# A change to a kernel

A Trainium2 kernel in Tile. Each change is traced through the code before it is run; then its result is given, and at the end why.

## The inputs

From the reference program:

~~~python
D_MODEL = 1024
BATCH = 1
SEQ = 2048
DEPTH = 1
HEAD_DIM = 64
FOX_HEADS = 8
SB_HEADS = 4
POOL_GROUPS = 4
POOL_WINDOWS = (2, 4, 8, 16)
POOL_GROUP_DIM = 64
FOX_W = FOX_HEADS * HEAD_DIM
SB_W = SB_HEADS * HEAD_DIM
POOL_W = POOL_GROUPS * POOL_GROUP_DIM
D_MIX = FOX_W + POOL_W + SB_W
Q_BLOCK = 128
EPS = 1e-6
NEG = -1e30
IN_SPLITS = (
    FOX_W, FOX_W, FOX_W, FOX_W,
    FOX_HEADS,
    POOL_W, POOL_W,
    SB_W, SB_W, SB_W, SB_W,
)
D_IN = sum(IN_SPLITS)
kernel_name = "hybrid_fox_pool_stickbreak_parallel_heads"
_drawn_inputs = setup_inputs
def setup_inputs(seed: int = 0) -> dict:
    key = jax.random.key(seed)
    ks = jax.random.split(key, 10)
    x = jax.random.normal(ks[0], (BATCH, SEQ, D_MODEL), jnp.float32)
    norm_g = 1.0 + 0.02 * jax.random.normal(ks[1], (DEPTH, D_MODEL), jnp.float32)
    w_in = jax.random.normal(ks[2], (DEPTH, D_MODEL, D_IN), jnp.float32) * D_MODEL ** -0.5
    b_f = jax.random.uniform(ks[3], (DEPTH, FOX_HEADS), jnp.float32, 1.0, 4.0)
    q_norm_g = 1.0 + 0.02 * jax.random.normal(ks[4], (DEPTH, HEAD_DIM), jnp.float32)
    k_norm_g = 1.0 + 0.02 * jax.random.normal(ks[5], (DEPTH, HEAD_DIM), jnp.float32)
    w_pool = jax.random.normal(ks[6], (DEPTH, POOL_GROUPS, POOL_GROUP_DIM, POOL_GROUP_DIM), jnp.float32) * POOL_GROUP_DIM ** -0.5
    pool_scale = 1.0 + 0.02 * jax.random.normal(ks[7], (DEPTH, POOL_W), jnp.float32)
    w_out = jax.random.normal(ks[8], (DEPTH, D_MIX, D_MODEL), jnp.float32) * D_MIX ** -0.5
    return {"x": x, "norm_g": norm_g, "w_in": w_in, "b_f": b_f, "q_norm_g": q_norm_g,
            "k_norm_g": k_norm_g, "w_pool": w_pool, "pool_scale": pool_scale, "w_out": w_out}
def setup_inputs(seed=0):
    import zlib
    import numpy as np
    out = dict(_drawn_inputs(seed))
    spreads = {}
    factors = {'norm_g': 5.034, 'q_norm_g': 8.0, 'k_norm_g': 8.0, 'pool_scale': 8.0}
    for name, (base, spread) in spreads.items():
        noise = np.random.default_rng([zlib.crc32(name.encode()), seed]).standard_normal(out[name].shape)
        drawn = base * np.exp(spread * noise) if base else spread * noise
        out[name] = __import__('jax').numpy.asarray(drawn.astype(out[name].dtype))
    for name, factor in factors.items():
        out[name] = (out[name] * factor).astype(out[name].dtype)
    return out
~~~

## The kernel

This version passes the check below. Parts that the changes do not touch are left out, as marked.

~~~python
import math
from contextlib import ExitStack, nullcontext
import concourse.bass as bass
import concourse.tile as tile
from concourse import mybir
from concourse._compat import with_exitstack
from concourse.masks import make_identity
F32 = mybir.dt.float32
F16 = mybir.dt.float16
BF16 = mybir.dt.bfloat16
AF = mybir.ActivationFunctionType
ALU = mybir.AluOpType
AX = mybir.AxisListType
PSUM = bass.MemoryType.PSUM
DRAM = bass.MemoryType.DRAM
P = 128
KT = 8
D = 1024
HD = 64
NH = 4
EPS = 1e-06
HS = 1024.0
WS = 32768.0
QS = 4096.0
PS = 16384.0
BS = 1024.0
NEG = -2.0 ** 120
LB = 5
SPD = 6
KPD = 2
MXD = 0
GTD = 0
BAL = 1
GR4 = 0
GR2 = 1
QSB = 2
SWE = 'vv'
KCE = 'v'
SCD = 5
M5 = 2
FE = 's'
OMS = 'g'
WLO = 'v'
XLO = 'v'
HSQ = 0
HAT = 0
HPV = 0
MAN = 0
HSC = 0
HFI = 0
HNM = 0
HGT = 0
HLG = 0
HLW = 0
HSP = 0
PJ = 4
SPB = 'sp'
RW = 13
CUN = 8
LEAD = 10
DEPTH = 3
TB = 4
PB = 5
FHIA = 'sv'
FHIB = 'ssv'
FLO = 'gg'
SHI = 'v'
SLO = 'gg'
SA = 'vvvg'
LX = 3
PAT = [5, 7, 9, 10, 11, 12, 12, 12, 13, 14, 14, 14, 15, 15, 15, 15]
XTRA = 29
LEAD0 = 19
LEADS = {0: 21, 1: 10, 2: 10, 3: 11, 4: 10, 5: 10, 6: 10, 7: 6, 8: 6, 9: 9, 10: 16, 11: 12, 12: 16, 13: 17, 14: 23, 15: 19, 16: 16, 17: 14, 18: 10, 19: 21, 20: 18, 21: 10, 22: 7, 23: 8, 24: 9, 25: 8, 26: 21, 27: 15, 28: 14, 29: 23, 30: 18, 31: 27, 32: 24, 33: 23, 34: 12, 35: 12, 36: 9, 37: 10, 38: 5, 39: 0, 40: 0, 41: 3, 42: 13, 43: 8, 44: 4, 45: 6, 46: 9}
VB = 5
GB = 1
XD = 9
HQ = 'yyyyyyyy'
HF = 3
OG = 'g'
OGN = 0
LAH = (1, 1, 1, 3, 2)
XB = 2
HPX = (0, 0, 0, 0, 0)
QB4 = 'y'
QW = 'y'
QPARK = 's'
QLX = 's'
QGAT = 'y'
QCD = 'g'
QSPR = 'y'
QMIX = 'y'
QOL = 'y'
QOR = 'y'
QOUT = 'y'
PN = 8
MN = 0
ML = 0
OA = 0
IA = (15,)
IB = (0, 15)
IS = (0, 15)
IO = (0,)
# ... lines 104 to 110 left out
PBK = 4
CU0 = 2
LTA = (16, 16, 20)
LTB = (16, 16, 20)
LTS = (10, 10, 10)
KB = 5
QB = 1
QNB = 1
QTB = 3
WINDOWS = (2, 4, 8, 16)
@with_exitstack
def hybrid(ctx: ExitStack, tc, xN, w_in, w_pT, w_out, ng, b_f, qg, kg, w_pool, p_scale, bands, out):
    nc = tc.nc
    v, s, g, t, sy = nc.vector, nc.scalar, nc.gpsimd, nc.tensor, nc.sync
    S = xN.shape[0]
    NT = S // P
    CH = min(1024, S)
    const = ctx.enter_context(tc.tile_pool(name="const", bufs=1))
    wpl = ctx.enter_context(tc.tile_pool(name="wpl", bufs=KT))
    big = ctx.enter_context(tc.tile_pool(name="big", bufs=1))
    xp = ctx.enter_context(tc.tile_pool(name="xp", bufs=2))
    at = ctx.enter_context(tc.tile_pool(name="at", bufs=2))
    sm = ctx.enter_context(tc.tile_pool(name="sm", bufs=3))
    pj = ctx.enter_context(tc.tile_pool(name="pj", bufs=PJ, space=PSUM))
    ps = ctx.enter_context(tc.tile_pool(name="ps", bufs=2, space=PSUM))
    po = ctx.enter_context(tc.tile_pool(name="po", bufs=8 - 4 - PJ, space=PSUM)) if PJ < 4 else pj
    ot = "o" if PJ < 4 else "pj"
    def first(n):
        return tc.high_priority(offset=n) if n else nullcontext()
    def pick(pattern, k):
        return {"v": v, "g": g, "s": s}[pattern[k % len(pattern)]]
    def dq(k):
        return {"y": sy, "s": s, "g": g}[k]
    waiting = []
    def later(k, fn):
        if k:
            waiting.append([k, fn])
        else:
            fn()
    def tick(k=1):
        for w_ in waiting:
            w_[0] -= k
        due = [w_ for w_ in waiting if w_[0] <= 0]
        waiting[:] = [w_ for w_ in waiting if w_[0] > 0]
        for _, fn in due:
            fn()
    dr = ctx.enter_context(tc.tile_pool(name="dr", bufs=1, space=DRAM))
    mix = [dr.tile([P, D], F32, name=f"mix{j}", tag=f"mix{j}") for j in range(NT)]
    gat = [dr.tile([P, D], F32, name=f"gat{j}", tag=f"gat{j}") for j in range(NT)]
    xTd = [dr.tile([P, 2, KT, P], F16, name=f"xTd{j}", tag=f"xTd{j}") for j in range(NT)]
    cd = [dr.tile([8, P], F32, name=f"cd{j}", tag=f"cd{j}") for j in range(NT)]
    s.preload_act_table_set("natural_log_exp_and_others")
    ident = const.tile([P, P], F32, name="ident")
    make_identity(nc, ident)
    ones = const.tile([P, P], F32, name="ones")
    g.memset(ones, 1.0)
    tri = const.tile([P, P], F32, name="tri")
    g.affine_select(tri, ones, [[-1, P]], ALU.is_ge, 0.0, base=0, channel_multiplier=1)
    id16 = const.tile([P, P], BF16, name="id16")
    g.tensor_copy(id16, ident)
    zero = at.tile([P, P], BF16, name="zero", tag="oa")
    g.memset(zero, 0.0)
    cmask = const.tile([P, P], BF16, name="cmask")
    g.affine_select(cmask, zero, [[1, P]], ALU.is_ge, NEG, base=0, channel_multiplier=-1)
    ngt = const.tile([P, KT], F32, name="ngt")
    bft = const.tile([P, 8], F32, name="bft")
    qgt = const.tile([P, HD], F32, name="qgt")
    kgt = const.tile([P, HD], F32, name="kgt")
    gain = const.tile([P, HD], F32, name="gain")
    gmax = const.tile([P, 1], F32, name="gmax")
    ginv = const.tile([P, 1], F32, name="ginv")
    c1 = const.tile([P, 1], F32, name="c1")
    c1i = const.tile([P, 1], F32, name="c1i")
    def gains():
        v.tensor_tensor(gain, qgt, kgt, ALU.mult)
        v.tensor_reduce(gmax, gain, AX.X, ALU.max, apply_absolute_value=True)
        v.tensor_scalar(gmax, gmax, 1e-20, None, ALU.max, ALU.bypass)
        v.reciprocal(ginv, gmax)
        v.tensor_scalar(gain, gain, ginv[:, 0:1], None, ALU.mult, ALU.bypass)
        v.tensor_scalar(c1, gmax, 1.0 / (8.0 * QS * QS), None, ALU.mult, ALU.bypass)
        v.reciprocal(c1i, c1)
    tiny = const.tile([P, 1], F32, name="tiny")
    g.memset(tiny, 1e-30)
    nsum = const.tile([P, 8], F32, name="nsum")
    g.memset(nsum, 0.0)
    def rsqrt(y, a, n, tag):
        l_ = sm.tile([P, n], F32, name=f"l_{tag}", tag=f"rs{n}")
        s.activation(l_, a, AF.Ln)
        s.activation(y, l_, AF.Exp, scale=-0.5)
        q_ = sm.tile([P, n], F32, name=f"q_{tag}", tag=f"rs{n}")
        v.tensor_tensor(q_, y, y, ALU.mult)
        v.tensor_tensor(q_, q_, a, ALU.mult)
        v.tensor_scalar(q_, q_, -0.5, 1.5, ALU.mult, ALU.add)
        v.tensor_tensor(y, y, q_, ALU.mult)
    class Weights:
        def __init__(self, name, src, c0, widths, gains):
            self.name, self.src, self.c0, self.widths, self.gains = name, src, c0, widths, gains
            self.n = sum(widths)
            self.fa = const.tile([P, KT * len(widths)], F32, name=f"fa{name}")
            self.nf = KT * len(widths)
        def raw(self, kt, a, what):
            c = self.c0 + sum(self.widths[:a])
            wr = xp.tile([P, self.widths[a]], F32, name=f"{what}{self.name}_{kt}_{a}", tag="raw", bufs=LX)
            dq(QW).dma_start(wr, self.src[kt * P:(kt + 1) * P, c:c + self.widths[a]])
            return wr
        def measure(self, kt):
            for a, n in enumerate(self.widths):
                wr = self.raw(kt, a, "wm")
                junk = at.tile([P, n], BF16, name=f"jk{self.name}_{kt}_{a}", tag="pp", bufs=PB)
                acc = self.fa[:, a * KT + kt:a * KT + kt + 1]
                s.activation(junk, wr, AF.Square, scale=ngt[:, kt:kt + 1] if self.gains else 1.0, accum_out=acc)
        def scale(self):
            nm = self.name
            fs = sm.tile([P, 2], F32, name=f"fs{nm}", tag="fs", bufs=1)
            g.memset(fs, 0.0)
            v.tensor_reduce(fs[:, 0:1], self.fa[:, 0:self.nf], AX.X, ALU.add)
            pb = ps.tile([P, 1024], F32, name=f"pb{nm}", tag="sp") if SPB == "sp" else pj.tile([P, 512], F32, name=f"pb{nm}", tag="pj") if SPB == "pj" else po.tile([P, 512], F32, name=f"pb{nm}", tag=ot)
            t.matmul(pb[:, 0:2], ones, fs, start=True, stop=True)
            sw = const.tile([P, 1], F32, name=f"sw{nm}")
            s.activation(sw, pb[:, 0:1], AF.Ln, bias=tiny[:, 0:1])
            s.activation(sw, sw, AF.Exp, scale=-0.5)
            v.tensor_scalar(sw, sw, WS, None, ALU.mult, ALU.bypass)
            iw = const.tile([P, 1], F32, name=f"iw{nm}")
            v.reciprocal(iw, sw)
            ks = const.tile([P, KT], F32, name=f"ks{nm}")
# ... lines 236 to 254 left out
        def slots(self, kt, a):
            if a:
                return const.tile([P, 2, self.widths[a]], F16, name=f"w{self.name}_{kt}_{a}")
            return wpl.tile([P, 2, self.widths[a]], F16, name=f"w{self.name}_{kt}", tag="w")
        def fetch(self, kt):
            n = self.widths[0]
            if kt == 0:
                self.held = big.tile([P, KT, n], F32, name="held", tag="aux")
                self.heldf = sm.tile([P, KT, self.widths[1]], F32, name="heldf", tag="heldf", bufs=1)
                s.dma_start(self.heldf, self.src[:, self.c0 + n:self.c0 + self.n].rearrange("(k p) c -> p k c", p=P))
                self.raw = lambda kt, a, what: self.heldf[:, kt] if a else self.held[:, kt]
            sy.dma_start(self.held[:, kt], self.src[kt * P:(kt + 1) * P, self.c0:self.c0 + n])
        def weigh(self, kt, eng):
            held = self.held[:, kt]
            junk = at.tile([P, self.widths[0]], BF16, name=f"jh_{kt}", tag="L", bufs=LB) if eng is s else at.tile([P, self.widths[0]], BF16, name=f"jh_{kt}", tag="pp", bufs=PB)
            acc = self.fa[:, kt:kt + 1]
            if eng is s:
                s.activation(junk, held, AF.Square, scale=ngt[:, kt:kt + 1], accum_out=acc)
            else:
                v.tensor_tensor_reduce(junk, held, held, self.g2[:, kt:kt + 1], 0.0, ALU.mult, ALU.add, acc)
        def weigh_few(self):
            self.g2 = sm.tile([P, KT], F32, name="g2", tag="g2", bufs=1)
            v.tensor_tensor(self.g2, ngt, ngt, ALU.mult)
            jf = at.tile([P, KT, 8], F32, name="jf", tag="oa")
            v.tensor_tensor(jf, self.heldf, ngt.unsqueeze(2).broadcast_to([P, KT, 8]), ALU.mult)
            v.tensor_tensor(jf, jf, jf, ALU.mult)
            v.tensor_reduce(self.fa[:, KT:KT + 1], jf, AX.XY, ALU.add)
    def project(psum, x, w, a, c0, n):
        for kt in range(KT):
            wt = w.w[kt][a]
            for i, (xa, wa) in enumerate(((0, 0), (0, 1), (1, 0))):
                t.matmul(psum, x[:, xa, kt, :], wt[:, wa, c0:c0 + n], start=(kt == 0 and i == 0), stop=(kt == KT - 1 and i == 2))
            yield
    def project_few(psum, x, w):
        for kt in range(KT):
            wt = w.w[kt][1]
            n = w.widths[1]
            t.matmul(psum[:, 0:2 * n], x[:, 0, kt, :], wt, start=kt == 0, stop=False)
            t.matmul(psum[:, 0:n], x[:, 1, kt, :], wt[:, 0, :], start=False, stop=kt == KT - 1)
            yield
    def together(gens):
        for kt in range(KT):
            for gen in gens:
                next(gen)
                yield
    def pairs16(hi, lo, src, scale, eng=v):
        s.activation(hi, src, AF.Copy, scale=scale)
        eng.scalar_tensor_tensor(lo, src, scale, hi, ALU.mult, ALU.subtract)
    def rows_of(j):
        xn = xp.tile([P, D], F32, name=f"xn{j}", tag="raw", bufs=LX)
        sy.dma_start(xn, xN[j * P:(j + 1) * P, :])
        return xn
    def squares(j, xn):
        junk = at.tile([P, D], BF16, name=f"xj{j}", tag="pp", bufs=PB)
        ssq = sm.tile([P, 1], F32, name=f"ssq{j}", tag="ssq")
        s.activation(junk, xn, AF.Square, accum_out=ssq)
        return ssq
    def unit_of(j, ssq):
        v.tensor_scalar(ssq, ssq, 1.0 / D, EPS, ALU.mult, ALU.add)
        r = sm.tile([P, 1], F32, name=f"r{j}", tag="r")
        rsqrt(r, ssq, 1, f"x{j}")
        v.tensor_scalar(r, r, HS, None, ALU.mult, ALU.bypass)
        return r
    def make_x(j, rows=None):
        if rows is None:
            xn = rows_of(j)
            rows = xn, unit_of(j, squares(j, xn))
        xn, r = rows
        return transpose_rows(xn, r, f"x{j}", j)
    def transpose_rows(src, scale, tag, park=None):
        pp = at.tile([P, 2 * D], F16, name=f"pp{tag}", tag="pp", bufs=PB)
        pairs16(pp[:, 0:D], pp[:, D:2 * D], src, scale[:, 0:1], pick(XLO, park or 0))
        x = xp.tile([P, 2, KT, P], F16, name=f"xT{tag}", tag="xT", bufs=XB)
        sy.dma_start_transpose(x.rearrange("p a k t -> p (a k) t"), pp)
        if park is not None:
            keep_x(park, x)
        return x
    def keep_x(j, x):
        later(KPD, lambda: dq(QPARK).dma_start(xTd[j], x))
    def load_x(j, ph):
        x = xp.tile([P, 2, KT, P], F16, name=f"xT{ph}{j}", tag="xT", bufs=XB)
        dq(QLX).dma_start(x, xTd[j])
        return x
    def chunks(base):
        if S - base <= CH:
            return [(base, S)]
        cut = (base + (512 if base % 512 == 0 else 0)) // 512 * 512 + 512 if not BAL else (S - 512 if base >= S - 1536 else S - CH)
        cut = S - CH if not BAL else cut
        return [(base, cut), (cut, S)]
    def scores(h, qT, Kc, c0, c1_, tag, mask):
        sp = ps.tile([P, 1024], F32, name=f"sp{tag}", tag="sp")
        off = c0 % 512
        b = c0
        while b < c1_:
            e = min(c1_, (b // 512 + 1) * 512)
            m_ = mask and b == c0
            for a in range(2):
                t.matmul(sp[:, b - c0 + off:e - c0 + off], qT[:, a * NH + h, :], Kc[b // 512][:, h, b % 512:b % 512 + e - b], start=(a == 0), stop=(a == 1 and not m_))
            if m_:
                t.matmul(sp[:, off:off + P], id16, cmask, start=False, stop=True)
            b = e
        return sp[:, off:off + c1_ - c0]
    def group(n):
        return 4 if n <= GR4 * P else 2 if n <= GR2 * P else 1
    shared = {}
    def split_t(p32, n, tag, h, all_, hi_eng, lo_eng):
        G = group(all_)
        k = h % G
        if k == 0:
            shared["pp"] = at.tile([P, 2 * CH], F16, name=f"pp{tag}", tag="pp", bufs=PB)
            shared["tt"] = at.tile([P, 2 * CH // P, P], F16, name=f"tt{tag}", tag="tt", bufs=TB)
        if G == 1:
            pp, tt = shared.pop("pp"), shared.pop("tt")
        else:
            pp, tt = shared["pp"], shared["tt"]
        o_ = 2 * n * k
        hi, lo = pp[:, o_:o_ + n], pp[:, o_ + n:o_ + 2 * n]
        if hi_eng is s:
            s.copy(hi, p32)
        else:
            hi_eng.tensor_copy(hi, p32)
        lo_eng.tensor_tensor(lo, p32, hi, ALU.subtract)
        if k == G - 1:
            sy.dma_start_transpose(tt[:, :2 * n * G // P, :], pp[:, :2 * n * G])
        return tt[:, o_ // P:(o_ + 2 * n) // P]
    def pv(o, h, parts, Vc):
        first = True
        for n_, (c0, c1_, tt) in enumerate(parts):
            nb = (c1_ - c0) // P
            for b in range(nb):
                jj = c0 // P + b
                vt = Vc[jj // 4][:, jj % 4, h, :]
                last = n_ == len(parts) - 1 and b == nb - 1
                t.matmul(o[:, 0:P], tt[:, b, :], vt, start=first, stop=False)
                t.matmul(o[:, 0:HD], tt[:, nb + b, :], vt[:, 0:HD], start=False, stop=last)
                first = False
    def heads(ap):
        return ap.rearrange("p (h d) -> p h d", h=NH)
    placed, spread_, mixed = set(), set(), set()
    def stacks(tag, j, qsrc, ksrc, sc, Kc):
        st = at.tile([P, 2, NH, P], F16, name=f"st{tag}", tag="qs", bufs=QSB)
        pairs16(st[:, 0, :, 0:HD], st[:, 0, :, HD:P], heads(ksrc), sc)
        pairs16(st[:, 1, :, 0:HD], st[:, 1, :, HD:P], heads(qsrc), sc)
        qT = at.tile([P, 2 * NH, P], F16, name=f"qT{tag}", tag="qT", bufs=QTB)
        if j % 4 == 3:
            Kc[j // 4] = big.tile([P, NH, 512], F16, name=f"K{tag}", tag="K", bufs=KB)
        o_ = (j % 4) * P
        sy.dma_start_transpose(qT, st.rearrange("p a h d -> p (a h d)"))
        def place():
            pick(KCE, 0).tensor_copy(Kc[j // 4][:, :, o_:o_ + P], qT[:, 0:NH])
            for k in range(2):
                pick(SWE, k).tensor_copy(qT[k * HD:k * HD + HD, 0:NH], qT[HD - k * HD:P - k * HD, NH:2 * NH])
            placed.add(tag)
        later(SCD, place)
        return qT
    def values(ph, i, j, Vc, src):
        if i % 4 == 0:
            Vc[j // 4] = big.tile([P, 4, NH, P], F16, name=f"V{ph}_{i}", tag="V", bufs=VB)
        vt = Vc[j // 4][:, j % 4, :, :]
        pairs16(vt[:, :, 0:HD], vt[:, :, HD:P], heads(src), 1.0 / WS)
    ring = [0]
    def keep_gate(ph, i, j, src, iw, c):
        if ph == "p" or ph == "s" and i > 2:
            gt = phases[3].spare(ring[0] % 7)
            ring[0] += 1
        else:
            gt = at.tile([P, 256], F32, name=f"gt{ph}_{i}", tag="gt", bufs=GB)
        with first(HGT):
            s.activation(gt, src, AF.Copy, scale=iw[:, 0:1])
        later(GTD, lambda: dq(QGAT).dma_start(gat[j][:, c:c + 256], gt))
    class Fox:
        def __init__(self, ph, w, cols):
            self.ph, self.w, self.cols = ph, w, cols
            self.first = ph == "a"
            self.col = 0 if self.first else 256
            self.Vc = {}
            self.ctx = {}
            self.late = []
        def start(self):
            ph = self.ph
            self.Kc = {}
            iw = self.w.iw
            if not self.first:
                self.room()
            self.i2 = const.tile([P, 1], F32, name=f"i2{ph}")
            v.tensor_scalar(self.i2, iw, iw[:, 0:1], 1.0 / HD, ALU.mult, ALU.mult)
            self.iq = const.tile([P, 1], F32, name=f"iq{ph}")
            v.tensor_scalar(self.iq, iw, QS, None, ALU.mult, ALU.bypass)
            self.iv = const.tile([P, 1], F32, name=f"iv{ph}")
            v.tensor_scalar(self.iv, iw, WS, None, ALU.mult, ALU.bypass)
        def room(self):
            self.negc = big.tile([P, NH, S], F32, name=f"negc{self.ph}", tag="aux")
        def x(self, i):
            j = NT - 1 - i
            return make_x(j) if self.first else load_x(j, self.ph)
        def forget(self, i, j, x, cff):
            pf = pj.tile([P, 512], F32, name=f"pf{i}", tag="pj")
            for _ in project_few(pf, x, self.w):
                pass
            return pf, self.logs(i, pf)
        def logs(self, i, pf, scale=None):
            u = sm.tile([P, 8], F32, name=f"u{i}", tag="u")
# ... lines 457 to 461 left out
            e = sm.tile([P, 8], F32, name=f"e{i}", tag="e")
            s.activation(e, u, AF.Abs)
            s.activation(e, e, AF.Exp, scale=-1.0)
            w1 = sm.tile([P, 8], F32, name=f"w1{i}", tag="w1")
            v.tensor_scalar(w1, e, 1.0, None, ALU.add, ALU.bypass)
            lw = sm.tile([P, 8], F32, name=f"lw{i}", tag="lw")
# ... lines 468 to 471 left out
            nl = sm.tile([P, 8], F32, name=f"nl{i}", tag="nl")
# ... lines 473 to 475 left out
        def cumulate(self, i, j, pf, nl):
            t.matmul(pf[:, 64:72], tri, nl, start=True, stop=False)
            t.matmul(pf[:, 64:72], ones, nsum, start=False, stop=True)
            v.tensor_tensor(nsum, nsum, nl, ALU.add)
            cn = sm.tile([P, 8], F32, name=f"cn{i}", tag="cn")
            v.tensor_copy(cn, pf[:, 64:72])
            return pf, cn
        def rows(self, i, j, pf, cn):
            t.transpose(pf[0:8, 128:256], cn, ident)
            cr = sm.tile([8, P], F32, name=f"cr{i}", tag="cr")
            v.tensor_copy(cr, pf[0:8, 128:256])
            dq(QCD).dma_start(cd[j], cr)
        def begin(self, xn):
            self.pf0 = po.tile([P, 512], F32, name="pf0", tag=ot)
            self.both = ps.tile([P, 1024], F32, name="pqkv0", tag="sp")
            xt = ps.tile([P, 1024], F32, name="xt0", tag="sp")
            for kt in range(KT):
                t.transpose(xt[:, kt * P:(kt + 1) * P], xn[:, kt * P:(kt + 1) * P], ident)
            self.xg = at.tile([P, KT, P], F32, name="xg0", tag="tt", bufs=TB)
            v.tensor_tensor(self.xg, xt.rearrange("p (k b) -> p k b", k=KT), ngt.unsqueeze(2).broadcast_to([P, KT, P]), ALU.mult)
        def direct(self, kt):
            w = self.w
            edge = dict(start=kt == 0, stop=kt == KT - 1)
            t.matmul(self.pf0[:, 0:8], self.xg[:, kt], w.heldf[:, kt], **edge)
            for c in (0, 512):
                t.matmul(self.both[:, c:c + 512], self.xg[:, kt], w.held[:, kt, c:c + 512], **edge)
        def opened(self, r):
            j = NT - 1
            rr = sm.tile([P, 1], F32, name="r0", tag="r0", bufs=1)
            v.tensor_scalar(rr, r, 1.0 / HS, None, ALU.mult, ALU.bypass)
            f0 = sm.tile([P, 1], F32, name="f0", tag="f0", bufs=1)
            v.tensor_scalar(f0, r, self.w.sw[:, 0:1], None, ALU.mult, ALU.bypass)
            self.qkv0 = at.tile([P, 1024], F32, name="qkv0", tag="L", bufs=LB)
# ... lines 509 to 524 left out
        def second(self, x):
            w = self.w
            self.pf1 = pj.tile([P, 512], F32, name="pf1", tag="pj")
            self.both1 = ps.tile([P, 1024], F32, name="pqkv1", tag="sp")
            gens = [project_few(self.pf1, x, w)]
            gens += [project(self.both1[:, c:c + 512], x, w, 0, c, 512) for c in (0, 512)]
            for kt in range(KT):
                for gen in gens:
                    next(gen)
                yield
        def seconded(self):
            pqk, pvg = self.both1[:, 0:512], self.both1[:, 512:1024]
            nl = self.logs(1, self.pf1)
            self.late.append((self.pf1, nl, 1))
            self.normed(1, NT - 2, pqk)
            values(self.ph, 1, NT - 2, self.Vc, pvg[:, 0:256])
            keep_gate(self.ph, 1, NT - 2, pvg[:, 256:512], self.w.iw, 0)
        def belated(self, n):
            for k, (pf, nl, i) in enumerate(self.late):
                if n == CU0 + 2 * k:
                    self.pfc = self.cumulate(i, NT - 1 - i, pf, nl)
                elif n == CU0 + 2 * k + 1:
                    self.rows(i, NT - 1 - i, *self.pfc)
                    self.spread(NT - 1 - i)
                    if k == 1:
                        self.late = []
        def spread(self, j):
            h0 = 0 if self.first else NH
            blk = slice(j * P, (j + 1) * P)
            negc = self.negc
            def send():
                dq(QSPR).dma_start(negc[:, :, blk], cd[j][h0:h0 + NH, :].partition_broadcast(P))
                spread_.add(f"{self.ph}_{NT - 1 - j}")
            later(SPD, send)
        def proj(self, i, x):
            ph, w = self.ph, self.w
            j = NT - 1 - i
            cq, cv, cff = self.cols
            h0 = 0 if self.first else NH
            if self.first and i < 2:
                for _ in range(16):
                    yield
                return
            pqk = pj.tile([P, 512], F32, name=f"pqk{ph}_{i}", tag="pj")
            if i in (IA if self.first else IB):
                pvg = pj.tile([P, 512], F32, name=f"pvg{ph}_{i}", tag="pj")
                if cff is not None:
                    pf, nl = self.forget(i, j, x, cff)
                n = 0
                for _ in together([project(pqk, x, w, 0, cq, 512), project(pvg, x, w, 0, cv, 512)]):
                    n += 1
                    if n == 12 and cff is not None:
                        pf, cn = self.cumulate(i, j, pf, nl)
                    elif n == 15 and cff is not None:
                        self.rows(i, j, pf, cn)
                    yield
                self.normed(i, j, pqk)
                self.spread(j)
                values(ph, i, j, self.Vc, pvg[:, 0:256])
                keep_gate(ph, i, j, pvg[:, 256:512], w.iw, h0 * HD)
                return
            if cff is not None:
                with first(HLG):
                    pf, nl = self.forget(i, j, x, cff)
            n = 0
            for _ in project(pqk, x, w, 0, cq, 512):
                n += 1
                self.belated(n)
                if cff is not None:
                    if n == CUN:
                        pf, cn = self.cumulate(i, j, pf, nl)
                    elif n == RW:
                        self.rows(i, j, pf, cn)
                yield
            self.normed(i, j, pqk)
            pvg = pj.tile([P, 512], F32, name=f"pvg{ph}_{i}", tag="pj")
            for _ in project(pvg, x, w, 0, cv, 512):
                n += 1
                if n == RW and cff is not None:
                    self.rows(i, j, pf, cn)
                yield
            self.spread(j)
            values(ph, i, j, self.Vc, pvg[:, 0:256])
            keep_gate(ph, i, j, pvg[:, 256:512], w.iw, h0 * HD)
        def normed(self, i, j, pqk):
            for _ in self.stages(i, j, pqk):
                pass
        def stages(self, i, j, pqk):
            ph = self.ph
            qn = at.tile([P, 512], F32, name=f"qn{ph}_{i}", tag="qn", bufs=QNB)
            s.activation(qn, pqk, AF.Square)
            ss = sm.tile([P, 8], F32, name=f"ss{ph}_{i}", tag="ss")
            yield
            v.tensor_reduce(ss, qn.rearrange("p (h d) -> p h d", d=HD), AX.X, ALU.add)
            v.tensor_scalar(ss, ss, self.i2[:, 0:1], EPS, ALU.mult, ALU.add)
            f = sm.tile([P, 8], F32, name=f"f{ph}_{i}", tag="f")
            rsqrt(f, ss, 8, f"qk{ph}_{i}")
            yield
            v.tensor_scalar(f, f, self.iq[:, 0:1], None, ALU.mult, ALU.bypass)
            v.tensor_tensor(qn.rearrange("p (h d) -> p h d", d=HD), pqk.rearrange("p (h d) -> p h d", d=HD),
                            f.unsqueeze(2).broadcast_to([P, 2 * NH, HD]), ALU.mult)
            g.tensor_tensor(heads(qn[:, 256:512]), heads(qn[:, 256:512]), gain.unsqueeze(1).broadcast_to([P, NH, HD]), ALU.mult)
            yield
            self.ctx[i] = stacks(f"{ph}_{i}", j, qn[:, 0:256], qn[:, 256:512], 1.0, self.Kc)
        def qk(self, i, h):
            ph, negc = self.ph, self.negc
            j = NT - 1 - i
            qT = self.ctx[i]
            cs = list(chunks(j * P))
            n_ = len(cs)
            mm = sm.tile([P, 2], F32, name=f"mm{ph}_{i}_{h}", tag="mm")
            ls = []
            for a, (c0, c1_) in enumerate(cs):
                tag = f"{ph}_{i}_{h}_{a}"
                sp = scores(h, qT, self.Kc, c0, c1_, tag, a == 0)
                lt = at.tile([P, CH], F32, name=f"L{tag}", tag="L", bufs=LB)
                lt = lt[:, :c1_ - c0]
                with first(HSP):
                    v.tensor_tensor_reduce(lt, sp, negc[:, h, c0:c1_], c1[:, 0:1], 4 * NEG if a == 0 else mm[:, a - 1:a],
                                           ALU.add, ALU.max, mm[:, a:a + 1])
                ls.append(lt)
            nm = sm.tile([P, 1], F32, name=f"nm{ph}_{i}_{h}", tag="nm")
            v.tensor_scalar(nm, mm[:, n_ - 1:n_], -1.0, math.log(PS), ALU.mult, ALU.add)
            if h == 0:
                self.la = sm.tile([P, 2, NH], F32, name=f"la{ph}_{i}", tag="la")
            la = self.la
            parts = []
            for a, (c0, c1_) in enumerate(cs):
                s.activation(ls[a], ls[a], AF.Exp, bias=nm[:, 0:1], accum_out=la[:, a, h:h + 1])
                tt = split_t(ls[a], c1_ - c0, f"{ph}_{i}_{h}_{a}", h, S - j * P, pick(FHIA if ph == "a" else FHIB, h + a), pick(FLO, h + a))
                parts.append((c0, c1_, tt))
            return parts, (la, n_)
        def weighted(self, i, sums):
            la, n_ = sums
            if n_ == 2:
                v.tensor_tensor(la[:, 0], la[:, 0], la[:, 1], ALU.add)
            rl = sm.tile([P, NH], F32, name=f"rl{self.ph}_{i}", tag="rl")
            v.reciprocal(rl, la[:, 0])
            v.tensor_scalar(rl, rl, self.iv[:, 0:1], None, ALU.mult, ALU.bypass)
            pick(OMS, 0).tensor_tensor(heads(self.om), heads(self.om), rl.unsqueeze(2).broadcast_to([P, NH, HD]), ALU.mult)
        def pv(self, i, h, parts, rl):
            j = NT - 1 - i
            if h == 0:
                self.om = at.tile([P, 256], F32, name=f"om{self.ph}_{i}", tag="om")
            self.finish(self.om, h, parts, f"{self.ph}_{i}_{h}")
            if h == NH - 1:
                self.weighted(i, rl)
                c = self.col
                om = self.om
                def send():
                    dq(QMIX).dma_start(mix[j][:, c:c + 256], om)
                    mixed.add((self.ph, j))
                later(MXD, send)
        def finish(self, om, h, parts, tag):
            o = po.tile([P, 512], F32, name=f"o{tag}", tag=ot)
            pv(o, h, parts, self.Vc)
            v.tensor_reduce(om[:, h * HD:(h + 1) * HD], o[:, 0:P].rearrange("p (a d) -> p d a", a=2), AX.X, ALU.add)
    class Stick(Fox):
        def __init__(self, w):
            self.ph, self.w = "s", w
            self.Vc, self.ctx, self.late = {}, {}, []
            self.first = False
            self.col = 768
        def start(self):
            iw = self.w.iw
            self.Kc = {}
            self.c2 = const.tile([P, 1], F32, name="c2")
            v.tensor_scalar(self.c2, iw, iw[:, 0:1], WS * WS / 8.0, ALU.mult, ALU.mult)
            self.nc2 = const.tile([P, 1], F32, name="nc2")
            v.tensor_scalar(self.nc2, self.c2, -1.0, None, ALU.mult, ALU.bypass)
            self.io = const.tile([P, 1], F32, name="io")
            v.tensor_scalar(self.io, iw, WS / PS, None, ALU.mult, ALU.bypass)
        def proj(self, i, x):
            w = self.w
            j = NT - 1 - i
            pqk = pj.tile([P, 512], F32, name=f"pqks_{i}", tag="pj")
            if i in IS:
                pvg = pj.tile([P, 512], F32, name=f"pvgs_{i}", tag="pj")
                yield from together([project(pqk, x, w, 0, 0, 512), project(pvg, x, w, 0, 512, 512)])
            else:
                yield from project(pqk, x, w, 0, 0, 512)
            qT = stacks(f"s_{i}", j, pqk[:, 0:256], pqk[:, 256:512], 1.0 / WS, self.Kc)
            if i not in IS:
                pvg = pj.tile([P, 512], F32, name=f"pvgs_{i}", tag="pj")
                yield from project(pvg, x, w, 0, 512, 512)
            values("s", i, j, self.Vc, pvg[:, 0:256])
            keep_gate("s", i, j, pvg[:, 256:512], w.iw, 768)
            self.ctx[i] = qT
        def qk(self, i, h):
            j = NT - 1 - i
            qT = self.ctx[i]
            parts = []
            rprev = None
            for a, (c0, c1_) in enumerate(chunks(j * P)):
                tag = f"s_{i}_{h}_{a}"
                n = c1_ - c0
                sp = scores(h, qT, self.Kc, c0, c1_, tag, False)
                beta = at.tile([P, CH], F32, name=f"be{tag}", tag="L", bufs=LB)
                s.activation(beta[:, :n], sp, AF.Sigmoid, scale=self.c2[:, 0:1])
                rr = at.tile([P, CH + 1], F32, name=f"rr{tag}", tag="L", bufs=LB)
                gg = rr[:, 1:n + 1]
                s.activation(gg, sp, AF.Sigmoid, scale=self.nc2[:, 0:1])
                if a == 0:
                    g.affine_select(beta[:, 0:P], beta[:, 0:P], [[1, P]], ALU.is_gt, 0.0, base=0, channel_multiplier=-1)
                    g.affine_select(gg[:, 0:P], gg[:, 0:P], [[1, P]], ALU.is_gt, 1.0, base=0, channel_multiplier=-1)
                if rprev is None:
                    g.memset(rr[:, 0:1], PS)
                    init = PS
                else:
                    g.tensor_copy(rr[:, 0:1], rprev)
                    init = rprev
                v.tensor_tensor_scan(gg, gg, gg, init, ALU.mult, ALU.bypass)
                rprev = rr[:, n:n + 1]
                pick(SA, h + a).tensor_tensor(beta[:, :n], beta[:, :n], rr[:, 0:n], ALU.mult)
                tt = split_t(beta[:, :n], n, tag, h, S - j * P, pick(SHI, h + a), pick(SLO, h + a))
                parts.append((c0, c1_, tt))
            return parts, None
        def weighted(self, i, sums):
            s.activation(self.om, self.om, AF.Copy, scale=self.io[:, 0:1])
    class Pool:
        ph = "p"
        def __init__(self, w):
            self.w = w
            self.px = {}
        def x(self, i):
            return load_x(NT - 1 - i, "p")
        def fold(self, kt):
            w = self.w
            if kt == 0:
                self.wq = const.tile([P, 2, P], F32, name="wq")
                dq(QB4).dma_start(self.wq, w_pool)
                self.wts = []
                for k in range(2):
                    self.wts.append(big.tile([P, D], F32, name=f"wpT{k}", tag="KV"[k], bufs=(KB, VB)[k]))
                    dq(QW).dma_start(self.wts[k], w_pT[k])
                self.folded = []
            pq = pj.tile([P, 512], F32, name=f"pq{kt}", tag="pj")
            for k in range(2):
                t.matmul(pq[:, k * P:(k + 1) * P], self.wts[k][:, kt * P:(kt + 1) * P], self.wq[:, k, :], start=True, stop=True)
            fq = at.tile([P, 256], F32, name=f"fq{kt}", tag="fq", bufs=2)
            if FE[kt % len(FE)] == "s":
                s.copy(fq, pq[:, 0:256])
            else:
                v.tensor_copy(fq, pq[:, 0:256])
            self.folded.append(dr.tile([P, 256], F32, name=f"wf{kt}", tag=f"wf{kt}"))
            dq(QMIX).dma_start(self.folded[kt], fq)
            def raw(kt, a, what):
                wr = xp.tile([P, 512], F32, name=f"{what}p_{kt}", tag="raw", bufs=LX)
                dq(QW).dma_start(wr[:, 0:256], self.folded[kt])
                dq(QW).dma_start(wr[:, 256:512], w.src[kt * P:(kt + 1) * P, w.c0 + 256:w.c0 + 512])
                return wr
            w.raw = raw
        def fetch(self):
            self.bt = self.aux[:, 8192:10240].rearrange("p (a k b) -> p a k b", a=4, k=4)
            self.pst = self.aux[:, 10752:11264].bitcast(F32)
            dq(QB4).dma_start(self.aux[:, 8192:10240].rearrange("p (a b) -> p a b", a=16), bands)
            dq(QB4).dma_start(self.pst, p_scale.partition_broadcast(P))
        def start(self):
            iw = self.w.iw
            v.tensor_scalar(self.pst, self.pst, iw[:, 0:1], WS / BS, ALU.mult, ALU.mult)
        def proj(self, i, x):
            w = self.w
            j = NT - 1 - i
            pp = pj.tile([P, 512], F32, name=f"pp_{i}", tag="pj")
            n = 0
            for _ in project(pp, x, w, 0, 0, 512):
                n += 1
                if n == PN and i > 0:
                    self.pool(i - 1)
                yield
            o_ = 11264 + 512 * (i % 3)
            pxh, pxl = self.aux[:, o_:o_ + 256], self.aux[:, o_ + 256:o_ + 512]
            pairs16(pxh, pxl, pp[:, 0:256], 1.0 / WS)
            keep_gate("p", i, j, pp[:, 256:512], w.iw, 512)
            self.px[i] = (pxh, pxl)
        def spare(self, k):
            o_ = 12800 + 512 * k
            return self.aux[:, o_:o_ + 512].bitcast(F32)
        def pool(self, i):
            pxh, pxl = self.px[i]
            if i:
                prh, prl = self.px[i - 1]
                terms = ((pxh, 0), (pxl, 0), (prh, 1), (prl, 1))
            else:
                terms = ((pxh, 2), (pxl, 2), (pxh, 3))
            j = NT - 1 - i
            po_ = pj.tile([P, 512], F32, name=f"po_{i}", tag="pj")
            for k in range(4):
                kc = slice(k * HD, (k + 1) * HD)
                for n, (px, b) in enumerate(terms):
                    t.matmul(po_[:, kc], self.bt[:, b, k, :], px[:, kc], start=n == 0, stop=n == len(terms) - 1)
            ym = at.tile([P, 256], F32, name=f"ym_{i}", tag="om")
            v.tensor_tensor(ym, po_[:, 0:256], self.pst, ALU.mult)
            def send():
                dq(QMIX).dma_start(mix[j][:, 512:768], ym)
                mixed.add(("p", j))
            later(MXD, send)
    class Out:
        ph = "o"
        def __init__(self, w):
            self.w = w
            self.sc = {}
        def start(self):
            pass
        def x(self, i):
            tick(1 << 30)
            j = NT - 1 - i
            assert all((p_, j) in mixed for p_ in "absp")
            mt = xp.tile([P, D], F32, name=f"mt_{i}", tag="raw", bufs=LX)
            dq(QOL).dma_start(mt, mix[j])
            gt = at.tile([P, D], F32, name=f"go_{i}", tag="L", bufs=LB)
            dq(QOL).dma_start(gt, gat[j])
            sg = at.tile([P, D], F32, name=f"sg_{i}", tag="L", bufs=LB)
            s.activation(sg, gt, AF.Sigmoid)
            pick(OG, 0 if i < OGN else 1).tensor_tensor(mt, mt, gt, ALU.mult)
            mx = sm.tile([P, 1], F32, name=f"mx_{i}", tag="mx")
            v.tensor_tensor(mt, mt, sg, ALU.mult)
            v.tensor_reduce(mx, mt, AX.X, ALU.max, apply_absolute_value=True)
            v.tensor_scalar(mx, mx, 1e-30, None, ALU.max, ALU.bypass)
            inv = sm.tile([P, 1], F32, name=f"inv_{i}", tag="inv")
            v.reciprocal(inv, mx)
            v.tensor_scalar(inv, inv, WS, None, ALU.mult, ALU.bypass)
            un = sm.tile([P, 1], F32, name=f"un_{i}", tag="un", bufs=4)
            v.reciprocal(un, inv)
            v.tensor_tensor(un, un, self.w.iw, ALU.mult)
            self.sc[i] = un
            return transpose_rows(mt, inv, f"m{i}")
        def proj(self, i, x):
            j = NT - 1 - i
            xn = at.tile([P, D], F32, name=f"xr_{i}", tag="L", bufs=LB)
            dq(QOR).dma_start(xn, xN[j * P:(j + 1) * P, :])
            un = self.sc.pop(i)
            if i in IO:
                prs = [pj.tile([P, 512], F32, name=f"pr_{i}_{k}", tag="pj") for k in range(2)]
                yield from together([project(prs[k], x, self.w, 0, k * 512, 512) for k in range(2)])
            for k in range(2):
                if i in IO:
                    pr = prs[k]
                else:
                    pr = pj.tile([P, 512], F32, name=f"pr_{i}_{k}", tag="pj")
                    yield from project(pr, x, self.w, 0, k * 512, 512)
                c = slice(k * 512, (k + 1) * 512)
                v.scalar_tensor_tensor(xn[:, c], pr, un[:, 0:1], xn[:, c], ALU.mult, ALU.add)
                if i == NT - 1:
                    dq(QOUT).dma_start(out[j * P:(j + 1) * P, c], xn[:, c])
            if i < NT - 1:
                dq(QOUT).dma_start(out[j * P:(j + 1) * P, :], xn)
    ws = [Weights("a", w_in, 0, [1024, 8], True), Weights("b", w_in, 1032, [1024], True),
          Weights("s", w_in, 2056, [1024], True),
          Weights("p", w_in, 3080, [512], True), Weights("o", w_out, 0, [1024], False)]
    phases = [Fox("a", ws[0], (0, 512, 0)), Fox("b", ws[1], (0, 512, None)), Stick(ws[2]), Pool(ws[3]), Out(ws[4])]
    def load_weights(n):
        w = ws[n]
        if n == 3:
            aux = big.tile([P, 16384], F16, name="auxp", tag="aux")
            phases[3].aux = aux
            wp = aux[:, 0:8192].rearrange("p (k a n) -> p k a n", k=KT, a=2)
            for _ in w.load(lambda kt, a: wp[:, kt]):
                pass
            phases[3].fetch()
        else:
            for _ in w.load(w.slots):
                pass
    NA = 3
    SEG = (16, 16, 16, 8, 16)
# ... lines 890 to 899 left out
    def need_x(u):
        while made[0] <= min(u, len(units) - 1):
            n, i = units[made[0]]
            with tc.high_priority(offset=HPX[n]):
                xs[made[0]] = phases[n].x(i)
            made[0] += 1
    def tail():
        yield
        phases[3].pool(NT - 1)
        yield
    def with_tail(gen):
        tl = tail()
        for n, _ in enumerate(gen):
            if n % 3 == 1:
                next(tl, 0)
            yield
    def projections():
        for u, (n, i) in enumerate(units):
            need_x(u + (2 if units[u + 2:u + 3] == [(4, 0)] and OA else LAH[n]))
            if i == 0 and n:
                phases[n].start()
            gen = phases[n].proj(i, xs.pop(u, None))
            yield from with_tail(gen) if (n, i) == (4, 0) else gen
            if i == NT - 1 and n < 3:
                with first(HLW):
                    load_weights((1, 2, 4)[n])
            if n == 2 and i == 1:
                load_weights(3)
    def opening():
        w, ph = ws[0], phases[0]
        w.nf = KT + 1
        last, prev, third = NT - 1, NT - 2, NT - 3
        with tc.manual_schedule():
            x0 = rows_of(last)
            s.dma_start(ngt, ng)
            for kt in range(KT):
# ... lines 936 to 940 left out
            s.dma_start(kgt, kg.partition_broadcast(P))
            s0 = squares(last, x0)
            ph.begin(x0)
            w.weigh(0, s)
            w.weigh_few()
            r0 = unit_of(last, s0)
            w.weigh(1, s)
            s1 = squares(prev, x1)
# ... lines 949 to 958 left out
            for kt in range(KT):
                if kt == PBK:
                    w.scale()
                ph.direct(kt)
            ph.start()
# ... lines 964 to 977 left out
        for k in (1, 2):
            keep_x(NT - 1 - k, xs[k])
        make_x(last, (x0, r0))
    stream = projections()
    done = [0]
    def advance(k):
        while done[0] <= k:
            if next(stream, 0) == 0:
                done[0] = 1 << 30
                tick(1 << 30)
                return
            done[0] += 1
            tick()
    pending = []
    def drain(n):
        while len(pending) > n:
            ph_, i_, h_, parts, sc = pending.pop(0)
            with first(HPV):
                ph_.pv(i_, h_, parts, sc)
# ... lines 997 to 1035 left out
    cur, prev, first = (np.zeros((P, 4, P), np.float32) for _ in range(3))
# ... lines 1037 to 1044 left out
    cur, prev, first = cur * np.float32(BS), prev * np.float32(BS), first * np.float32(BS)
    hi = first.astype(np.float16)
    lo = (first - hi.astype(np.float32)).astype(np.float16)
    return np.concatenate([cur.astype(np.float16), prev.astype(np.float16), hi, lo], axis=1)
def _columns():
    import numpy as np
    r = np.arange
    fq, fk, fv, fg, ff = (r(0, 512), r(512, 1024), r(1024, 1536), r(1536, 2048), r(2048, 2056))
    px, pg = r(2056, 2312), r(2312, 2568)
    sb = r(2568, 3592)
    a, b = slice(0, 256), slice(256, 512)
    return np.concatenate([fq[a], fk[a], fv[a], fg[a], ff, fq[b], fk[b], fv[b], fg[b], sb, px, pg])
def kernel(**inputs):
# ... lines 1058 to 1061 left out
    S = a["x"].shape[1]
# ... lines 1063 to 1081 left out
    for name, arr in arrays.items():
        arr = np.ascontiguousarray(arr)
        feed[f"in_{name}_dram"] = arr
        args.append(nc.dram_tensor(f"in_{name}_dram", arr.shape, mybir.dt.from_np(arr.dtype), kind="ExternalInput").ap())
    args.append(nc.dram_tensor("out_0_dram", (S, D), F32, kind="ExternalOutput").ap())
# ... lines 1087 to 1091 left out
~~~

## The check

Each version is built for the chip and then run in the instruction-level simulator with its race detector on. The run must end, and the outputs must be finite and agree with the reference within bounds. A version can fail by a data race, a semaphore race, a deadlock, NaN or inf, wrong values, a read of memory that it has not written, or a refusal by the build. The simulator fills memory that was never written with NaN and refuses most reads of bytes that still belong to an earlier tile. Tile gives a tile its slot at its first write; tiles of one tag take their slots in the order in which the code first writes them, while other ready work may be reordered; a deadlock over slots is found when the kernel is built. The race detector takes semaphore waits and drains, with what follows from them, as order. Queue order serves between TensorE's matmuls and transposes, except in the row-tile case below; on another engine it does not order a compute instruction's write after an earlier compute instruction's read, whatever the distance. It also counts as data races, when nothing orders them, two engines on one PSUM bank and 32-partition quadrant, reads included; two matmuls from different row tiles of one tiling mode into one bank and quadrant; and two Pool instructions in which different Q7 cores both read or both write the same 16 partitions, the cores being counted from each operand's start partition. A wait on an engine's compute instruction covers its earlier compute instructions. Most reads of SBUF or PSUM bytes last written under another tensor's name are refused, padding included.

## Change 1, to the kernel above

~~~diff
--- before.py
+++ after.py
@@ -25,7 +25,7 @@
 PS = 16384.0
 BS = 1024.0
 NEG = -2.0 ** 120
-LB = 5
+LB = 4
 SPD = 6
 KPD = 2
 MXD = 0
@@ -64,9 +64,8 @@
 FHIA = 'sv'
 FHIB = 'ssv'
 FLO = 'gg'
-SHI = 'v'
+SHI = 's'
 SLO = 'gg'
-SA = 'vvvg'
 LX = 3
 PAT = [5, 7, 9, 10, 11, 12, 12, 12, 13, 14, 14, 14, 15, 15, 15, 15]
 XTRA = 29
@@ -685,15 +684,49 @@
             self.Vc, self.ctx, self.late = {}, {}, []
             self.first = False
             self.col = 768
+            self.vr, self.own = {}, {}
         def start(self):
             iw = self.w.iw
             self.Kc = {}
-            self.c2 = const.tile([P, 1], F32, name="c2")
-            v.tensor_scalar(self.c2, iw, iw[:, 0:1], WS * WS / 8.0, ALU.mult, ALU.mult)
             self.nc2 = const.tile([P, 1], F32, name="nc2")
-            v.tensor_scalar(self.nc2, self.c2, -1.0, None, ALU.mult, ALU.bypass)
+            v.tensor_scalar(self.nc2, iw, iw[:, 0:1], -WS * WS / 8.0, ALU.mult, ALU.mult)
             self.io = const.tile([P, 1], F32, name="io")
-            v.tensor_scalar(self.io, iw, WS / PS, None, ALU.mult, ALU.bypass)
+            v.tensor_scalar(self.io, iw, 2.0 * WS / PS, None, ALU.mult, ALU.bypass)
+            self.nio = const.tile([P, 1], F32, name="nio")
+            v.tensor_scalar(self.nio, iw, -WS / PS, None, ALU.mult, ALU.bypass)
+            sel = const.tile([P, 3, P], F16, name="sel")
+            m = at.tile([P, 3, P], F32, name="selm", tag="L", bufs=LB)
+            g.memset(m, 0.0)
+            g.affine_select(m[:, 0], m[:, 0], [[-1, P]], ALU.not_equal, 0.5, base=0, channel_multiplier=1)
+            g.affine_select(m[:, 0], m[:, 0], [[-1, P]], ALU.not_equal, -0.5, base=1, channel_multiplier=1)
+            g.affine_select(m[:, 1], m[:, 1], [[-1, P]], ALU.not_equal, -0.5, base=1 - P, channel_multiplier=1)
+            g.affine_select(m[:, 2], m[:, 2], [[0, P]], ALU.not_equal, 1.0, base=1 - P, channel_multiplier=1)
+            v.tensor_copy(sel, m)
+            self.sel = sel
+        def steps(self, i, j):
+            vt = self.vr[i]
+            pd = pj.tile([P, 512], F32, name=f"pd_{i}", tag="pj")
+            def times(out, terms):
+                for n, (m, x) in enumerate(terms):
+                    t.matmul(out, self.sel[:, m], x, start=n == 0, stop=n == len(terms) - 1)
+            hi, lo = vt[:, :, 0:HD], vt[:, :, HD:P]
+            times(pd[:, 0:256], ((0, hi), (0, lo)))
+            if i == 0:
+                times(pd[:, 256:512], ((2, hi), (2, lo)))
+                self.last = const.tile([P, 256], F32, name="vlast")
+                s.activation(self.last, pd[:, 256:512], AF.Copy, scale=self.nio[:, 0:1])
+            else:
+                up = self.vr.pop(i - 1)
+                uh, ul = up[:, :, 0:HD], up[:, :, HD:P]
+                times(pd[:, 256:512], ((0, uh), (0, ul), (1, hi), (1, lo)))
+                q = j + 1
+                if q // 4 not in self.Vc:
+                    self.Vc[q // 4] = big.tile([P, 4, NH, P], F16, name=f"Vs_{i}", tag="V", bufs=VB)
+                wt = self.Vc[q // 4][:, q % 4]
+                pairs16(wt[:, :, 0:HD], wt[:, :, HD:P], heads(pd[:, 256:512]), 1.0)
+            own = at.tile([P, NH, P], F16, name=f"vo_{i}", tag="vo", bufs=3)
+            pairs16(own[:, :, 0:HD], own[:, :, HD:P], heads(pd[:, 0:256]), 1.0)
+            self.own[i] = own
         def proj(self, i, x):
             w = self.w
             j = NT - 1 - i
@@ -707,40 +740,65 @@
             if i not in IS:
                 pvg = pj.tile([P, 512], F32, name=f"pvgs_{i}", tag="pj")
                 yield from project(pvg, x, w, 0, 512, 512)
-            values("s", i, j, self.Vc, pvg[:, 0:256])
+            vt = at.tile([P, NH, P], F16, name=f"vr_{i}", tag="fq", bufs=2)
+            pairs16(vt[:, :, 0:HD], vt[:, :, HD:P], heads(pvg[:, 0:256]), 1.0 / WS)
+            self.vr[i] = vt
             keep_gate("s", i, j, pvg[:, 256:512], w.iw, 768)
+            self.steps(i, j)
             self.ctx[i] = qT
         def qk(self, i, h):
             j = NT - 1 - i
             qT = self.ctx[i]
             parts = []
             rprev = None
+            if h == 0:
+                self.left = sm.tile([P, NH], F32, name=f"left_{i}", tag="left")
             for a, (c0, c1_) in enumerate(chunks(j * P)):
                 tag = f"s_{i}_{h}_{a}"
                 n = c1_ - c0
                 sp = scores(h, qT, self.Kc, c0, c1_, tag, False)
-                beta = at.tile([P, CH], F32, name=f"be{tag}", tag="L", bufs=LB)
-                s.activation(beta[:, :n], sp, AF.Sigmoid, scale=self.c2[:, 0:1])
                 rr = at.tile([P, CH + 1], F32, name=f"rr{tag}", tag="L", bufs=LB)
                 gg = rr[:, 1:n + 1]
                 s.activation(gg, sp, AF.Sigmoid, scale=self.nc2[:, 0:1])
-                if a == 0:
-                    g.affine_select(beta[:, 0:P], beta[:, 0:P], [[1, P]], ALU.is_gt, 0.0, base=0, channel_multiplier=-1)
+                if rprev is None:
                     g.affine_select(gg[:, 0:P], gg[:, 0:P], [[1, P]], ALU.is_gt, 1.0, base=0, channel_multiplier=-1)
-                if rprev is None:
                     g.memset(rr[:, 0:1], PS)
                     init = PS
                 else:
-                    g.tensor_copy(rr[:, 0:1], rprev)
+                    v.tensor_copy(rr[:, 0:1], rprev)
                     init = rprev
                 v.tensor_tensor_scan(gg, gg, gg, init, ALU.mult, ALU.bypass)
                 rprev = rr[:, n:n + 1]
-                pick(SA, h + a).tensor_tensor(beta[:, :n], beta[:, :n], rr[:, 0:n], ALU.mult)
-                tt = split_t(beta[:, :n], n, tag, h, S - j * P, pick(SHI, h + a), pick(SLO, h + a))
+                tt = split_t(rr[:, 0:n], n, tag, h, S - j * P, pick(SHI, h + a), pick(SLO, h + a))
                 parts.append((c0, c1_, tt))
-            return parts, None
-        def weighted(self, i, sums):
-            s.activation(self.om, self.om, AF.Copy, scale=self.io[:, 0:1])
+            g.tensor_copy(self.left[:, h:h + 1], rprev)
+            return parts, self.left
+        def pv(self, i, h, parts, left):
+            j = NT - 1 - i
+            if h == 0:
+                self.o = po.tile([P, 512], F32, name=f"os_{i}", tag=ot)
+            o = self.o[:, h * HD:(h + 1) * HD]
+            first = True
+            for n_, (c0, c1_, tt) in enumerate(parts):
+                nb = (c1_ - c0) // P
+                for b in range(nb):
+                    jj = c0 // P + b
+                    vt = self.own[i][:, h] if jj == j else self.Vc[jj // 4][:, jj % 4, h, :]
+                    last = n_ == len(parts) - 1 and b == nb - 1
+                    t.matmul(o, tt[:, b, :], vt[:, 0:HD], start=first, stop=False)
+                    t.matmul(o, tt[:, b, :], vt[:, HD:P], start=False, stop=False)
+                    t.matmul(o, tt[:, nb + b, :], vt[:, 0:HD], start=False, stop=last)
+                    first = False
+            if h == NH - 1:
+                om = at.tile([P, 256], F32, name=f"oms_{i}", tag="om")
+                g.tensor_tensor(heads(om), heads(self.last), left.unsqueeze(2).broadcast_to([P, NH, HD]), ALU.mult)
+                v.scalar_tensor_tensor(om, self.o[:, 0:256], self.io[:, 0:1], om, ALU.mult, ALU.add)
+                self.own.pop(i)
+                c = self.col
+                def send():
+                    dq(QMIX).dma_start(mix[j][:, c:c + 256], om)
+                    mixed.add((self.ph, j))
+                later(MXD, send)
     class Pool:
         ph = "p"
         def __init__(self, w):
@@ -832,7 +890,7 @@
             assert all((p_, j) in mixed for p_ in "absp")
             mt = xp.tile([P, D], F32, name=f"mt_{i}", tag="raw", bufs=LX)
             dq(QOL).dma_start(mt, mix[j])
-            gt = at.tile([P, D], F32, name=f"go_{i}", tag="L", bufs=LB)
+            gt = big.tile([P, D], F32, name=f"go_{i}", tag="KV"[i % 2], bufs=(KB, VB)[i % 2])
             dq(QOL).dma_start(gt, gat[j])
             sg = at.tile([P, D], F32, name=f"sg_{i}", tag="L", bufs=LB)
             s.activation(sg, gt, AF.Sigmoid)
~~~

### Trace

1. Hunks in order.
   - `LB` goes from 5 to 4. `SHI` becomes 's'. `SA` is removed.
   - `Stick.start` drops `c2`. It adds `nio`, `sel` [128,3,128] F16 and a temporary `selm` in tag "L". `io` doubles.
   - `steps` is new. It uses one "pj" bank `pd`, const `vlast`, V-tag tiles named `Vs_{i}`, and tag "vo" with 3 buffers.
   - `proj` puts raw values in tag "fq" (2 buffers).
   - `qk` drops `beta` and splits `rr` itself. It adds `left`.
   - `pv` is new, with one bank `self.o` for four heads. It replaces `weighted`.
   - `Out.x` moves `gt` from "L" to "K"/"V".

2. Algebra. With `rr[c]` = PS times the product of factors before column c, the old weight beta·rr equals rr[c] − rr[c+1]. The sum becomes Σ rr[c](v[c] − v[c−1]) − rr[end]·v[last], with v before the block's first column taken as 0. Is the mask kept? `gg` is 1.0 where column ≤ row, so those differences vanish, as the zeroed beta did. The algebra holds.

3. Selectors.
   - `m[:,0]` receives 0.5 where p = c and −0.5 where p − c + 1 = 0, so out[c] = 0.5x[c] − 0.5x[c−1] and out[0] = 0.5x[0].
   - `m[:,1]` with base −127 hits only p = 127, c = 0. It subtracts half of the lower block's last row.
   - `m[:,2]` has step 0 and fills row 127 with 1.0, a broadcast of the last row.
   - For block q = j+1 the terms are (0,uh),(0,ul),(1,hi),(1,lo), where hi/lo belong to block j, whose last row precedes q. This is correct.
   - 0.5, −0.5 and 1 are exact in F16.

4. Scales. `vt` is src/WS and the true value is src·iw. Differences carry 0.5 and rr carries PS, so 2·WS/PS·iw is right. `last` = vt·(−iw·WS/PS), times `left` = PS·R, gives −R·v. `nc2` equals the old negated `c2`. All scales agree.

5. Which V blocks are written before `pv`?
   - i=0: j=15, only jj=15, read from `own[0]`.
   - i=1: q=15 creates `Vc[3]` and writes slot 3; `own[1]` serves block 14.
   - i=5: q=11 creates `Vc[2]`.
   - i=15: q=1 is written, and block 0 comes from `own[15]`. `Vc[0]` slot 0 is never written, and never read either.
   - Four V tiles serve the phase, as the old i = 0, 4, 8, 12 did.

6. PSUM in `steps`. Group 0:256 finishes before group 256:512 starts. The second start clears written-bits of the bank, not data, and the first group receives no further accumulation. ACT and DVE then both read `pd`. Could they collide? Tile serializes two engines on one bank of one tensor. Operands `[P,4,64]` into 256 columns have the same form as `project_few`, which sends a 3-D `wt` into a flat output.

7. PSUM in `pv`. Heads use columns 0:64 through 192:256 of `self.o`. Each head's chain ends before the next head's `start=first`, because `pending` pops in order and PE keeps order. The clear leaves finished columns' data intact. DVE reads only after head 3. `om` comes first from GpSimd with SBUF operands only, then `v.scalar_tensor_tensor` takes one PSUM tensor. Both are legal.

8. Does holding `os_i` over four heads starve "pj" (4 slots)? In s projection at i=0 or 15, `pqk`, `pvg` and `pd` add three, for four in all. Pool has `pp` and `po_`; Out has two `pr`. Most of the transient tiles are emptied without needing a later `pv`; `pd` can wait for one through tag "vo" (step 9). For their data, the remaining heads of i need only Q, K and V already projected. The visible demand fits.

9. Tag "vo", 3 buffers: `own_{i+3}` waits for `pv(i,3)`. Leads in the s range are at most 24 stream steps, with 16 per unit, and `qT` already limits run-ahead with 3 buffers. Near the limit, `os_i` already has its slot and `pd_{i+3}` waits for the remaining heads' PE work, leaving two "pj" slots moving. No cycle appears. The outer loop's exact pacing is left out.

10. Tag "fq", 2 buffers: `vr_i` lives until the matmuls of `steps(i+1)`. At `vr_{i+1}` both are live; `vr_{i+2}` waits for completed PE work only. A `fold` tile in between would take the other slot and release it. Each is 1024 bytes.

11. Tag "L" with 4. A Fox head holds two. A Stick head holds two `rr`, where the second reads `rprev` of the first; formerly it needed four with betas. Out holds `sg` briefly and `xr`. `selm` is 1536 bytes and short-lived. Four suffice.

12. `gt` in K/V. The s phase fills four of five slots in each tag, and all s projections precede phase o. One slot remains to rotate, since each `go` is released after its multiply. Sizes are 4096 bytes in each case.

13. `rr` accesses. `rr[:,0:1]` comes from memset or `v.tensor_copy`, and 1..n from Sigmoid and scan, all before `split_t` reads 0:n. In-place scan is unchanged. `left` columns 0..3 are written by the four `qk` calls before head 3's `pv`. The tuple carries that i's `left`, and three buffers cover the three-head delay. The affine select on `gg` still runs only for a=0, since `rprev is None` holds only there.

14. Precision. PS = 16384 fits F16. `rr` and the differences are both hi/lo pairs, and only lo·lo is dropped. Errors near 2^-22 over 2048 terms give roughly 1e-5 relative if they add at random, so cancellation is mild.

15. Space. Added: `sel` 768, `vlast` 1024, `vo` 3072, `left` 96; total 4960. Removed: one L slot, 4100 padded to 4128. Net +832.
    - Large tiles: wpl 32768, K and V 40960, aux 32768, xp 20480, pp 20480, tt 16384, L 16512, qs 4096, qT 6144, qn 2048, gt 1024, fq 2048, om 2048, oa 512, vo 3072: 201344.
    - Visible const about 7104, visible sm about 3872, sum 212320.
    - About 208 KiB, about 212,800 bytes, is usable, leaving about 500 bytes for tiles in the left-out `logs`, `opened` and `load`. This is tight but within the limit on what is printed.

16. Opening. In the opening, the "L" users are `jh` junk tiles and `qkv0`. Junk is released by instructions issued earlier. Some lines are left out, but the printed ones show no hold of more than four.

17. Weighing. No certain fault was found. The remaining risks are the narrow SBUF margin and an unseen pacing of "vo" against "pj". The riskiest new access is `Vc` against `own` in `pv`, closed by `vt = self.own[i][:, h] if jj == j else ...` together with `q = j + 1` in `steps`. The forecast is a pass.

Verdict before the run: it passes the check (chance of passing: 75 in 100).

### Result

The version passed the check. It also gave the right result on a Trainium2 chip.

## Why change 1 passed

A near version deadlocked:

~~~text
DeadlockException: Deadlock detected!
Tile sps_15_3_0_15249 (needed by I-15250, InstMatmult from kernel.py::351) is waiting for a slot of tag 'sp' of pool 'ps' (bufs=2); all of that tag's slots are held by sps_15_2_0_15081, sps_15_2_1_15098.
Tile go_2_14951 (needed by I-14952, InstDMACopy from kernel.py::894) is waiting for a slot of tag 'tt' of pool 'at' (bufs=4); all of that tag's slots are held by tts_15_0_0_14740, tts_15_0_1_14754, tts_15_1_0_14903, tts_15_1_1_14917.
Tile mt_5_15504 (needed by I-15505, InstDMACopy from kernel.py::892) is waiting for a slot of tag 'raw' of pool 'xp' (bufs=3); all of that tag's slots are held by mt_2_14949, mt_3_15172, mt_4_15379.
[cut]
~~~

From that version to this one:

~~~diff
--- before.py
+++ after.py
@@ -891,5 +891,5 @@
             mt = xp.tile([P, D], F32, name=f"mt_{i}", tag="raw", bufs=LX)
             dq(QOL).dma_start(mt, mix[j])
-            gt = at.tile([P, D], F32, name=f"go_{i}", tag="tt", bufs=TB)
+            gt = big.tile([P, D], F32, name=f"go_{i}", tag="KV"[i % 2], bufs=(KB, VB)[i % 2])
             dq(QOL).dma_start(gt, gat[j])
             sg = at.tile([P, D], F32, name=f"sg_{i}", tag="L", bufs=LB)
~~~

The easiest place to break is the slot for `go_{i}` in `Out.x`, because output rows are prepared while the last Stick heads are still open. The near version put `go_{i}` in tag 'tt', which also holds the transposed weights. Its message shows `go_2` waiting while all four 'tt' slots are held by the two chunks each of heads 15_0 and 15_1. Those slots come free only after `pv` has read them.

Slots of one tag follow code order, so the 'tt' tiles of head 15_2 queue behind `go_2`. In tag "L" the `rr` tiles of head 15_2 likewise come after `sg_2`, whose first write reads `go_2`; without them the Sigmoid cannot read that head's `sp` tiles, so these stay held and `sps_15_3_0` waits. Likely `os_15` also queues in "pj" behind output accumulators that need `go_2`; the cut message does not name that link.

The passing line is `gt = big.tile([P, D], F32, name=f"go_{i}", tag="KV"[i % 2], bufs=(KB, VB)[i % 2])`. Stick fills four K and four V tiles out of five slots each, so `go_{i}` has a slot that no pending `pv` must release first, and 'tt' serves only attention weights in that phase. The rule on slot order comes from the stated behaviour of the tile framework, and the three waits from the message; the links through "L" and "pj" that close the cycle are inferred from the code.

The values hold too: `q = j + 1` writes each full block's differences, and `self.own[i][:, h] if jj == j` supplies the diagonal block.

The trace in hindsight. The forecast was right. Step 12 decided it: four of five slots are filled in each of K and V, leaving one to rotate `go` tiles. It did not follow what a tag shared with 'tt' would do. The space sum recounts to 201344 + 7104 + 3872 = 212320 bytes, against about 212,800. Steps 9, 15 and 16 rested partly on left-out lines: the outer pacing, small tiles in `logs`, `opened` and `load`, and the opening schedule. The result settles that the build found space and no slot cycle, and the output was right in the simulator and on the chip.

To carry over. When a prefetched tile moves to another pool tag, list who holds that tag's slots at that time and whether their release depends on work queued behind the prefetch; a tag with a slot free of such holders avoids the cycle.
